# A change to a kernel

A Trainium2 kernel in raw Bass. Each change is traced through the code before it is run; then its result is given, and at the end why.

## The inputs

From the reference program:

~~~python
D_MODEL = 1024
BATCH = 1
SEQ = 128
DEPTH = 2
DEC_BATCH = 1
DEC_SEQ = 512
PAST_LEN = 128
GRID_W = 64
MIX_WIDTH = D_MODEL
CONV_CH = D_MODEL // 4
HYENA_CH = D_MODEL // 4
FOURIER_CH = D_MODEL // 4
HEAD_DIM = 64
N_Q_HEADS = (D_MODEL // 4) // HEAD_DIM
N_KV_HEADS = N_Q_HEADS // 2
Q_PER_KV = N_Q_HEADS // N_KV_HEADS
ATT_CH = N_Q_HEADS * HEAD_DIM
IN_COLS = 2 * CONV_CH + 3 * HYENA_CH + FOURIER_CH + (N_Q_HEADS + 2 * N_KV_HEADS) * HEAD_DIM
CONV_WIDTH = 31
SHORT_WIDTH = 3
HYENA_ORDER = 2
HYENA_EMB = 33
HYENA_FFN = 64
HYENA_DECAY_TARGET = 1e-2
HYENA_FAST_PCT = 0.3
HYENA_SLOW_PCT = 1.5
HYENA_SHIFT = 0.05
WINDOW = 128
ATT_BLOCK = 128
ROPE_BASE = 10000.0
N_GROUPS = 4
EXPERTS_PER_GROUP = 8
N_EXPERTS = N_GROUPS * EXPERTS_PER_GROUP
TOP_K = 2
D_EXPERT = 256
MOE_BLOCK = 256
N_MOD = 6
EPS = 1e-6
NEG_INF = -1e30
kernel_name = "hybrid_prefix_diffusion_trunk_step"
~~~

The reference program's inputs, by name, type and shape:

~~~text
x_prompt: float32 [1, 128, 1024]
x_sample: float32 [1, 512, 1024]
cache_k: float32 [1, 2, 128, 2, 64]
cache_v: float32 [1, 2, 128, 2, 64]
c: float32 [1, 1024]
c_ctx: float32 [1024]
ada_w: float32 [2, 1024, 6144]
ada_b: float32 [2, 6144]
norm1_g: float32 [2, 1024]
norm2_g: float32 [2, 1024]
w_in: float32 [2, 1024, 2048]
conv_dw_w: float32 [2, 31, 256]
conv_dw_b: float32 [2, 256]
conv_ln_g: float32 [2, 256]
conv_ln_b: float32 [2, 256]
hy_short_w: float32 [2, 3, 768]
hy_short_b: float32 [2, 768]
hy_fw1: float32 [2, 33, 64]
hy_fb1: float32 [2, 64]
hy_freq1: float32 [2, 64]
hy_fw2: float32 [2, 64, 64]
hy_fb2: float32 [2, 64]
hy_freq2: float32 [2, 64]
hy_fw3: float32 [2, 64, 1024]
hy_fb3: float32 [2, 1024]
hy_d: float32 [2, 2, 256]
attn_sink: float32 [2, 4]
w_out: float32 [2, 1024, 1024]
router_coarse_w: float32 [2, 1024, 4]
router_coarse_b: float32 [2, 4]
router_fine_w: float32 [2, 1024, 32]
router_fine_b: float32 [2, 32]
exp_gate: float32 [2, 32, 1024, 256]
exp_up: float32 [2, 32, 1024, 256]
exp_down: float32 [2, 32, 256, 1024]
norm_f_g: float32 [1024]
~~~

## The kernel

This version passes the check below. Parts that the changes do not touch are left out, as marked.

~~~python
import numpy as np
import concourse.bass as bass
from concourse import mybir
from contextlib import ExitStack
F32 = mybir.dt.float32
I32 = mybir.dt.int32
U32 = mybir.dt.uint32
ALU = mybir.AluOpType
ACT = mybir.ActivationFunctionType
AX = mybir.AxisListType
P = 128
D = 1024
KC = D // P
LS, LP = 512, 128
T = LS + LP
NT = T // P
DEPTH = 2
CH = 256
# ... lines 19 to 23 left out
HD = 64
NG, EPG, NE, FE = 4, 8, 32, 256
TOPK = 2
SLOTS = 2
# ... lines 28 to 34 left out
NBLK = -(-(NE + NOVER) // SLOTS) * SLOTS
NSTAT = NE - 2 * SLOTS
# ... lines 37 to 42 left out
def constants():
# ... lines 44 to 66 left out
    lo, hi = np.log(1e-2) / 1.5, np.log(1e-2) / 0.3
    for L in (LS, LP):
# ... lines 69 to 71 left out
        rows = np.exp(-t * np.abs(np.linspace(lo, hi, CH))[None]) + 0.05
# ... lines 73 to 96 left out
def trunk(nc, io, out):
    ctx = ExitStack()
    with ctx:
        def sem(name):
            return ctx.enter_context(nc.semaphore(name))
        def sb(name, shape, dt=F32):
            return ctx.enter_context(nc.sbuf_tensor(name, shape, dt))
        def at(base, off, *dims):
            n = int(np.prod(dims))
            v = base[:, off:off + n]
            if len(dims) == 1:
                return v
            names = "abcde"[:len(dims)]
            return v.rearrange("p (" + " ".join(names) + ") -> p " + " ".join(names),
                               **{x: d for x, d in zip(names[1:], dims[1:])})
        X = sb("X", [P, NT, D])
        hT = sb("hT", [P, KC, T])
        yT = sb("yT", [P, KC, T])
# ... lines 115 to 126 left out
        ident, ones, mean_c, rot, tri, mask_l, mask_r = [sq[:, i, :] for i in range(7)]
        pick = sq[:, 7:11, :]
        iota = sb("iota", [P, P + NT * TOPK + 1])
        epsc = sb("epsc", [P, 1])
# ... lines 131 to 136 left out
        stat = sb("stat", [P, 3, 2, NT])
# ... lines 138 to 151 left out
        ckT = sb("ckT", [P, P])
        ast = sb("ast", [P, 2, 8, 4])
        rnorm = sb("rnorm", [P, 2, 4])
        wgt_ = sb("wgt", [P, 2, NT])
        wgt = [wgt_[:, q, :] for q in range(2)]
        work = sb("work", [P, 8192])
        hflat = hT[:, :, :].rearrange("p k t -> p (k t)")
        yflat = yT[:, :, :].rearrange("p k t -> p (k t)")
# ... lines 160 to 165 left out
        crs = at(work, CW + 2 * GW + 2 * CONV, CONV)
        crn = at(work, CW + 2 * GW + 3 * CONV, CONV)
        fX = at(work, 8192 - 3840, NT, CH)
        qraw = at(work, 8192 - 2560, 2, T)
        kraw = at(work, 8192 - 1280, T)
        vtok = at(work, 8192 - 640, NT, P)
        qrope = at(work, 0, 2, LS)
        krope = at(work, 1024, LS)
        prob = at(work, 1536, 4, 512)
        probT = at(work, 3584, 4, 512)
        u = ([yT[:, 2 + c, :] for c in range(2)] + [at(ring[:, 5, :], i * T, T) for i in range(3)]
             + [fw3_[:, 0:T]])
        zs = at(work, 3840, NT, CH)
        ctmp = at(work, 5120, 2, 2, 2, CH)
        ez = at(work, 7168, 2, 2, CH)
        zpm = at(work, 0, 2, 2, 2, CH)
        kspec = at(hflat, 0, 2, NT, CH)
        yspec = at(hflat, 2560, 2, NT, CH)
        feo = at(yflat, 0, 2, 2, 2, CH)
        fA = at(yflat, 2560, 2, 2, T)
# ... lines 186 to 192 left out
        ek = [at(iflat, 1024, 2, 2, CH), at(hflat, 0, 2, 2, CH)]
        evod = [at(b, 2560, NT, 2, CH) for b in (yflat, hflat)]
        knew = at(yflat, 0, 2, NT, CH)
        ftime = [at(iflat, 0, 2, 2, CH), at(work, 3072, 2, 2, CH)]
        fabs = [at(work, 3712, 2, 2, CH), at(work, 4096, 2, 2, CH)]
        fsum = [at(work, 4736, 2, 2, CH), at(work, 5120, 2, 2, CH)]
        FB = 6
# ... lines 200 to 206 stand in the diff
        g2b = at(yflat, 3072, 2, D)
        xg = at(work, 0, SLOTS, HALF)
        xe = at(work, 1024, SLOTS, 4, 2 * BR)
        ye = at(work, 2048, SLOTS, HALF)
# ... lines 211 to 218 stand in the diff
            R[0] += int(np.prod(dims))
            return at(yflat, o, *dims)
        ohs = at(work, 6144, 2 * NT, P)
        lg = at(work, 7424, NT, 36)
        ebt = at(work, 2 * D, NE, NE)
# ... lines 224 to 235 left out
        before = rt(NT + 1, NE)
# ... lines 237 to 262 left out
        ps = ctx.enter_context(nc.psum_tensor("ps", [P, 8, 512], F32))
# ... lines 264 to 276 left out
        w_full = [sem(f"w_full{b}") for b in range(4)]
# ... lines 278 to 285 left out
        st_sq = sem("st_sq")
        st_rt = sem("st_rt")
        st_dg = sem("st_dg")
        xn_ok = sem("xn_ok")
        hm_act = sem("hm_act")
        n_mm = sem("n_mm")
# ... lines 292 to 317 left out
        at_s = sem("at_s")
        at_max = sem("at_max")
        at_exp = sem("at_exp")
        at_t = sem("at_t")
        at_te = sem("at_te")
        at_pv = sem("at_pv")
        at_o = sem("at_o")
        yd_ok = sem("yd_ok")
        hy_lay = sem("hy_lay")
        hy_phase = sem("hy_phase")
        hy_sine = sem("hy_sine")
        hy_f = sem("hy_f")
# ... lines 330 to 339 left out
        k_out = sem("k_out")
# ... lines 341 to 370 left out
        ro_w = sem("ro_w")
# ... lines 372 to 396 left out
        d_y = sem("d_y")
        d_ye = sem("d_ye")
        nop = sem("nop")
        over_range = range(d_wg[0].num, nop.num + 1)
# ... lines 401 to 410 stand in the diff
        per_layer = {s.num: n for s, n in (
            (a_used, 24), (row_ev, 3), (ada_t, 3), (mods_ok, 8), (par_ev, 3),
            (fpar_in, 128), (par_in, 224),
            (st_sq, 10), (st_rt, 10), (st_dg, 10), (n_mm, 20), (h_act, 10), (h_dve, 10),
            (cv_mm, 4), (cv_sig, 3), (cv_glu, 2), (cv_tap, 2 * TAPS),
            (ln_mm, 1), (ln_ctr, 2), (ln_sq, 2), (ln_var, 1), (ln_rt, 2), (ln_out, 2), (ya_ok, 4),
            (fo_x, 5), (fo_xe, 5), (fo_a, 6), (fo_ae, 6), (fo_ac, 4), (fo_be, 2), (fo_b, 2), (yc_ok, 2),
            (at_mm, 5), (at_ev, 8), (at_rot, 3), (at_rope, 3), (kv_out, 32), (at_s, 20), (at_max, 5), (at_exp, 20),
            (at_t, 20), (at_te, 20), (at_pv, 5), (at_o, 20), (yd_ok, 5),
            (hy_lay, 3), (hy_phase, 2), (hy_sine, 2), (hy_f, 10), (hy_raw, 10), (hy_abs, 10), (hy_eo, 10), (hy_norm, 2),
            (hy_rn, 2), (hy_k, 6), (hy_es, 4), (hy_kd, 4), (hy_ke, 2), (hy_sum, 14), (k_out, 32), (k_in, 32),
            (hy_u, 7), (hy_u1, 7), (hy_uc, 7), (hy_zt, 4), (hy_z, 4), (hy_dz, 4), (hy_fz, 6), (hy_ez, 4),
            (hy_y0, 2), (hy_yp, 2), (hy_y, 4), (hy_inv, 4), (hy_zn, 4),
            (gb_mm, 8), (gb_ev, 8), (wo_mm, 10), (x_mid, 20), (hs_mm, 10), (hs_ev, 10),
            (hs_st[0], 48), (hs_st[1], 32), (ro_mm, 5), (ro_sub, 2), (ro_exp, 2), (ro_oh, 1), (ro_rank, 1), (ro_tab, 1),
            (ro_1h, 1), (ro_tm, 1), (ro_tok, 1), (ro_w, 1),
            (wg_full[0], 16 * NSTAT), (wg_full[1], 16 * NSTAT), (wd_full[0], 8 * NSTAT), (wd_full[1], 8 * NSTAT),
# ... lines 428 to 435 stand in the diff
        def wbuf(j, *dims):
            return at(ring[:, j % 4, :], 0, *dims)
        def w_count(l, j):
            return 16 * (2 + 3 * l + j // 4) + 16 * ((j % 4 == 3) * l + (j == OUT_U + 3))
        apos = [(4, 5, 0, 1, 2, 3)[p] if p < 6 else 4 if 24 <= p < 32 else 4 + p % 2 for p in range(24 * DEPTH)]
        def abuf(p, *dims):
            return at(ring[:, apos[p], :], 0, *dims)
        def a_sem(p):
            return w_full[apos[p]] if apos[p] < 4 else a_full[apos[p] - 4]
# ... lines 445 to 449 left out
        def norm_event(l, n, t):
            return 10 * l + 5 * n + t
# ... lines 452 to 458 left out
        def filter_parameters(eng, l):
            for dst, src in (
# ... lines 461 to 469 left out
                eng.dma_start(dst, src).then_inc(fpar_in, 16)
        @block.sync
        def _(sp):
            def table(dst, name, done):
                full = dst[:, :] if len(dst.shape) == 2 else dst[:, :, :]
                sp.dma_start(full, io["c_" + name]).then_inc(done, 16)
# ... lines 476 to 481 left out
            def in_unit(l, j):
                lo, n, k0, k1 = {0: (0, 512, 0, 4), 1: (0, 512, 4, 8), 2: (1280, 256, 0, 8), 3: (1536, 512, 0, 4),
                                 4: (1536, 512, 4, 8), 5: (512, 256, 0, 8), 6: (768, 256, 0, 8), 7: (1024, 256, 0, 8)}[j]
                if j in (4, 5):
                    sp.wait_ge(cv_mm, nth(l, cv_mm, 4))
                elif j == 6:
                    sp.wait_ge(fo_x, nth(l, fo_x, 5))
                elif j == 7:
                    sp.wait_ge(at_mm, nth(l, at_mm, 5))
                elif l == 0:
                    sp.wait_ge(a_used, 3 + j)
                w = io["w_in"][l].rearrange("(k p) n -> p k n", p=P)
                sp.dma_start(wbuf(j, k1 - k0, n), w[:, k0:k1, lo:lo + n]).then_inc(w_full[j % 4], 16)
            def out_unit(l, j):
                if j == 0:
                    sp.wait_ge(at_mm, nth(l, at_mm, 5))
                else:
                    sp.wait_ge(hy_u, nth(l, hy_u, 2 * j + 1))
                if j == 3:
                    w = io["w_out"][l][3 * CH:4 * CH, :].rearrange("(g r d) n -> g d r n", g=2, r=2)
                    for g in range(2):
                        sp.dma_start(wbuf(OUT_U + j, 2, D)[g * HD:(g + 1) * HD], w[g]).then_inc(w_full[j % 4], 16)
                    return
                w = io["w_out"][l].rearrange("(i p) n -> p i n", p=P)
                sp.dma_start(wbuf(OUT_U + j, 2, D), w[:, 2 * j:2 * j + 2, :]).then_inc(w_full[j % 4], 16)
            def spectra(l, o):
                sp.wait_ge(k_out, 16 * (2 * l + o + 1))
# ... lines 509 to 511 left out
            sp.dma_start(X[:, 0:4, :], io["x_sample"][0].rearrange("(t p) d -> p t d", p=P)).then_inc(x_in, 16)
            sp.dma_start(X[:, 4, :], io["x_prompt"][0]).then_inc(x_in, 16)
# ... lines 514 to 517 left out
            for l in range(DEPTH):
# ... lines 519 to 566 left out
                for n in range(NSTAT + SLOTS):
# ... lines 568 to 570 left out
                    elif n == 1:
                        sp.wait_ge(a_used, 24 * DEPTH)
# ... lines 573 to 581 left out
                turns = sp.value_load(nturn[0:1, 0:1], min_val=SLOTS, max_val=(NBLK - NSTAT) // SLOTS)
                with sp.Fori(1, turns) as j:
                    for s in range(SLOTS):
                        e = sp.value_load(ebi[0:1, bass.ds(j * SLOTS + (s + NSTAT), 1)], min_val=0, max_val=NE - 1)
                        sp.wait_ge(d_g, j * SLOTS + (s - 1))
# ... lines 587 to 607 stand in the diff
                    sp.sem_inc(over_clear)
            for t in range(NT):
                sp.wait_ge(y_fin, t + 1)
                dst = out["y_sample"][0, t * P:(t + 1) * P, :] if t < 4 else out["y_prompt"][0]
                sp.dma_start(dst, X[:, t, :]).then_inc(out_st, 16)
            sp.wait_ge(kv_out, 32 * DEPTH)
            sp.wait_ge(out_st, 16 * NT)
        @block.gpsimd
        def _(pool):
            def parameters(l):
                for dst, src in (
# ... lines 619 to 630 left out
                    pool.dma_start(dst, src).then_inc(par_in, 16)
            def router_weights(l):
                for n0, n1, name in ((0, NG, "router_coarse_w"), (NG, NG + NE, "router_fine_w")):
                    pool.dma_start(wr[:, :, n0:n1], io[name][l].rearrange("(k p) n -> p k n", p=P)).then_inc(par_in, 16)
# ... lines 635 to 653 left out
            pool.memset(epsc[:, :], EPS).then_inc(set_up, 1)
# ... lines 655 to 676 left out
            for l in range(DEPTH):
# ... lines 678 to 708 left out
                def scatter_rows(s, rows, done):
                    pool.indirect_dma_start(
                        Y_half, bass.IndirectOffsetOnAxis(ap=rows.bitcast(U32), axis=0), ye[:, s, :], None,
                        bounds_check=2 * T * TOPK - 1, oob_is_err=False).then_inc(done, 16)
# ... lines 713 to 728 left out
                turns = pool.value_load(nturn[0:1, 0:1], min_val=SLOTS, max_val=(NBLK - NSTAT) // SLOTS)
# ... lines 730 to 745 left out
                for s in range(SLOTS):
                    pool.wait_ge(d_xg[s], turns * 16 + 16)
                    pool.sem_inc(nop)
                    pool.wait_ge(d_yout[s], turns * 16 + 16)
                    pool.sem_inc(nop)
# ... lines 751 to 760 stand in the diff
        def _(pe):
            mm = nc.tensor.matmul
            tr = nc.tensor.transpose
# ... lines 764 to 831 left out
            def small_parameters(l):
# ... lines 833 to 835 left out
                for c in range(2):
                    tr(ps[:, b, c * ROWS:(c + 1) * ROWS], prm[:, c * P:(c + 1) * P], ident[0:ROWS, 0:ROWS])
                mm(ps[:, b, 104:144], ones[0:1, :], brow[:, :], start=True, stop=True)
                tr(ps[:, b, 144:272], ckv[:, 0, :], ident).then_inc(hy_lay, 1)
# ... lines 840 to 850 stand in the diff
            pe.wait_ge(c_ready, 1)
            ada(0)
            filter_second(0)
            pe.wait_ge(cond_in, 224)
            for l in range(DEPTH):
                last = tr(ps[:, 4, 64 * l:64 * l + 64], nbrow[l], ident[0:64, 0:64])
# ... lines 857 to 876 left out
            for l in range(DEPTH):
                if l:
                    pe.wait_ge(h_act, norm_event(l, 0, NT))
                    pe.wait_ge(h_dve, norm_event(l, 0, NT))
                else:
                    pe.wait_ge(mods_ok, 3)
                pe.wait_ge(w_full[0], w_count(l, CONV_U))
                pe.wait_ge(w_full[1], w_count(l, CONV_U + 1))
# ... lines 885 to 973 left out
                for j in range(3):
                    pe.wait_ge(w_full[(HY_U + j) % 4], w_count(l, HY_U + j))
# ... lines 976 to 993 left out
                last.then_inc(ln_var, 1)
                hyena_tile(0, 0, 4)
                pe.wait_ge(at_rope, nth(l, at_rope, 3))
                pe.wait_ge(hy_uc, nth(l, hy_uc, 1))
                def scores(i, m):
                    if i > 0:
                        pe.wait_ge(at_exp, nth(l, at_exp, 4 * (i - 1) + m + 3))
                    lo, hi = max(i - 1, 0), min(i + 2, 4)
                    for g in range(2):
                        p0 = HD * g
                        if i < 4:
                            mm(ps[:, 2 * g + m, 0:P], qraw[p0:p0 + HD, m, i * P:(i + 1) * P], ckT[p0:p0 + HD, :],
                               start=True, stop=True)
                        else:
                            mm(ps[:, 2 * g + m, 0:P], qraw[p0:p0 + HD, m, LS:T], kraw[p0:p0 + HD, LS:T],
                               start=True, stop=True).then_inc(at_s, 1)
                    if i < 4:
                        for g in range(2):
                            p0 = HD * g
                            mm(ps[:, 2 * g + m, P:P + (hi - lo) * P], qrope[p0:p0 + HD, m, i * P:(i + 1) * P],
                               krope[p0:p0 + HD, lo * P:hi * P], start=True, stop=True).then_inc(at_s, 1)
                for m in range(2):
                    scores(0, m)
                hyena_tile(0, 4, KC)
                pe.wait_ge(ln_rt, nth(l, ln_rt, 2))
                for i in range(NT):
                    lo, hi = max(i - 1, 0), min(i + 2, 4)
                    nk = 1 + hi - lo if i < 4 else 1
                    for h in range(4):
                        pe.wait_ge(at_o, nth(l, at_o, 4 * i + h + 1))
                        if h >= 2:
                            pe.wait_ge(at_te, nth(l, at_te, 4 * i + h - 1))
                        for t in range(nk):
                            last = tr(ps[:, 4 + h % 2, t * P:(t + 1) * P], prob[:, h, t * P:(t + 1) * P], ident)
                        last.then_inc(at_t, 1)
                        if i + 1 < NT and h >= 2:
                            scores(i + 1, h - 2)
                    hyena_tile(i + 1, 0, 4)
                    pe.wait_ge(at_te, nth(l, at_te, 4 * i + 4))
                    if i > 0:
                        pe.wait_ge(yd_ok, nth(l, yd_ok, i))
                    for t in range(nk):
                        for kv in range(2):
                            if i == 4:
                                v = vtok[:, 4, kv * HD:(kv + 1) * HD]
                            elif t == 0:
                                v = ckv[:, 1, kv * HD:(kv + 1) * HD]
                            else:
                                v = vtok[:, lo + t - 1, kv * HD:(kv + 1) * HD]
                            last = mm(ps[kv * HD:(kv + 1) * HD, 6, 0:2 * P], v, probT[:, 2 * kv:2 * kv + 2, t * P:(t + 1) * P],
                                      start=(t == 0), stop=(t == nk - 1))
                    last.then_inc(at_pv, 1)
                    hyena_tile(i + 1, 4, KC)
                pe.wait_ge(yd_ok, nth(l, yd_ok, NT))
                pe.wait_ge(hy_uc, nth(l, hy_uc, 6))
                for o in range(2):
                    for c in range(2):
                        if o:
                            pe.wait_ge(hy_zn, nth(l, hy_zn, c + 1))
                        for t in range(NT):
                            bank, col = (c, t * P) if t < 4 else (2 + c, 0)
                            last = tr(ps[:, bank, col:col + P], u[c][:, of_tile(t)], ident)
# ... lines 1056 to 1227 left out
                turns = pe.value_load(nturn[0:1, 0:1], min_val=SLOTS, max_val=(NBLK - NSTAT) // SLOTS)
                pe.wait_ge(d_xg[0], 16)
                rows_in(0).then_inc(d_xt, 1)
                with pe.Fori(0, turns) as j:
                    for s in range(SLOTS):
# ... lines 1233 to 1247 left out
                        down(s).then_inc(d_y, 1)
                pe.wait_ge(d_ye, turns * SLOTS + 1)
# ... lines 1250 to 1259 left out
        @block.scalar
        def _(act):
# ... lines 1262 to 1269 stand in the diff
                act.wait_ge(st_sq, e + 1)
                A(stat[:, 1, n, t:t + 1], stat[:, 0, n, t:t + 1], ACT.Sqrt, bias=epsc[:, :], scale=1.0 / D).then_inc(st_rt, 1)
            def modulate(l, n, t, bank):
                e = norm_event(l, n, t)
                g = 0 if t < 4 else 1
                act.wait_ge(n_mm, 2 * e + 1)
                for i in range(4):
                    last = A(hT[:, i, t * P:(t + 1) * P], ps[:, bank, i * P:(i + 1) * P], ACT.Identity,
                             scale=gain[:, l, n, i, g:g + 1], bias=mods[:, l, 2 * n, i, g:g + 1])
                last.then_inc(h_act, 1)
            def ada_rows(l, b):
                act.wait_ge(a_used, 24 * l + 8 * b + 8)
                r0, r1 = ((0, P), (64, P), (0, 64))[b]
                A(adarow[r0:r1, :], ps[r0:r1, 5, :], ACT.Copy).then_inc(row_ev, 1)
# ... lines 1284 to 1292 left out
            def filter_even(l, o, f):
# ... lines 1294 to 1297 left out
                A(ek[l][:, f, :, :], ps[:, FB, :].rearrange("p (q c) -> p q c", q=2), ACT.Copy).then_inc(hy_es, 1)
            def filter_store(l, o):
                fo = 2 * l + o
                if fo:
                    act.wait_ge(k_out, 16 * fo)
                act.wait_ge(hy_k, 3 * fo + 3)
                A(knew[:, :, 4, :], ps[:, FB, :].rearrange("p (q c) -> p q c", q=2), ACT.Copy).then_inc(hy_ke, 1)
                act.wait_ge(hy_ke, fo + 1)
                act.wait_ge(hy_kd, 2 * (fo + 1))
                act.dma_start(K_dram[fo], knew.rearrange("p q t c -> p (q t c)")).then_inc(k_out, 16)
            for q, name in enumerate(("c", "c_ctx")):
                act.dma_start(c_raw[:, q, :], (io["c"][0], io["c_ctx"])[q].rearrange("(p k) -> p k", k=KC)).then_inc(x_in, 16)
# ... lines 1310 to 1347 left out
            for l in range(DEPTH):
# ... lines 1349 to 1391 left out
                A(vtok[:, 0:4, :], ps[:, 6, :].rearrange("p (t c) -> p t c", t=4), ACT.Copy).then_inc(at_ev, 1)
                act.wait_ge(at_mm, nth(l, at_mm, 5))
                A(vtok[:, 4, :], ps[:, 7, P:2 * P], ACT.Copy)
                A(kvo[:, :, :], ps[:, 7, 0:256].rearrange("p (q c) -> p q c", q=2), ACT.Copy).then_inc(at_ev, 1)
                for c in range(2):
                    act.wait_ge(fo_b, nth(l, fo_b, c + 1))
                    A(fm[:, c, 0:LS], ps[:, 3 + c, :], ACT.Copy)
                    A(fm[:, c, LS:T], ps[:, 5 + c, 0:LP], ACT.Copy).then_inc(fo_be, 1)
# ... lines 1400 to 1403 left out
                for m in range(6):
                    last = A(u[m][:, LS:T], ps[:, (3, 6)[m // 4], m % 4 * P:(m % 4 + 1) * P], ACT.Identity,
                             scale=tap(m, 1), bias=tap(m, 3))
                last.then_inc(hy_u1, 1)
                act.wait_ge(ln_var, l + 1)
                A(crs[:, 0:LS], ps[:, 5, :], ACT.Sqrt, bias=epsc[:, :]).then_inc(ln_rt, 1)
                A(crs[:, LS:CONV], ps[:, 4, 0:CONV - LS], ACT.Sqrt, bias=epsc[:, :]).then_inc(ln_rt, 1)
# ... lines 1411 to 1416 left out
                def exponentials(i):
                    nk = (3, 4, 4, 3, 1)[i]
                    act.wait_ge(at_max, nth(l, at_max, i + 1))
                    A(ast[:, i % 2, 3, :], ast[:, i % 2, 2, :], ACT.Exp)
                    for h in range(4):
                        if i > 0:
                            act.wait_ge(at_t, nth(l, at_t, 4 * (i - 1) + h + 1))
                        A(prob[:, h, 0:nk * P], ps[:, h, 0:nk * P], ACT.Exp, bias=ast[:, i % 2, 1, h:h + 1], scale=HD ** -0.5,
                          accum_out=ast[:, i % 2, 4, h:h + 1]).then_inc(at_exp, 1)
                def middle_tap(m):
                    act.wait_ge(hy_u, nth(l, hy_u, m + 2))
                    A(u[m][:, 0:LS], ps[:, 7, :], ACT.Identity, scale=tap(m, 1), bias=tap(m, 3)).then_inc(hy_u1, 1)
# ... lines 1429 to 1431 left out
                for i in range(NT):
                    nk = (3, 4, 4, 3, 1)[i]
                    for h in range(4):
                        act.wait_ge(at_t, nth(l, at_t, 4 * i + h + 1))
                        if i > 0 and h == 0:
                            act.wait_ge(at_pv, nth(l, at_pv, i))
                        A(probT[:, h, 0:nk * P], ps[:, 4 + h % 2, 0:nk * P], ACT.Copy).then_inc(at_te, 1)
                    if i + 1 < NT:
                        exponentials(i + 1)
                    middle_tap(i + 1)
                    act.wait_ge(at_pv, nth(l, at_pv, i + 1))
                    A(yT[:, 6:8, i * P:(i + 1) * P], ps[:, 6, 0:2 * P].rearrange("p (q t) -> p q t", q=2), ACT.Copy) \
                        .then_inc(yd_ok, 1)
                for o in range(2):
                    for c in range(2):
                        act.wait_ge(hy_zt, nth(l, hy_zt, 2 * o + c + 1))
                        A(zs[:, 0:4, c * P:(c + 1) * P], ps[:, c, :].rearrange("p (t c) -> p t c", t=4), ACT.Copy)
                        A(zs[:, 4, c * P:(c + 1) * P], ps[:, 2 + c, 0:P], ACT.Copy).then_inc(hy_z, 1)
                    for f in range(2):
                        act.wait_ge(hy_fz, nth(l, hy_fz, 3 * o + 2 + f))
                        A(ez[:, f, :, :], ps[:, 2 * f, :].rearrange("p (q c) -> p q c", q=2), ACT.Copy).then_inc(hy_ez, 1)
                def gate_rows(r, dst):
                    for h in range(2):
                        for g in range(2):
                            act.wait_ge(gb_mm, nth(l, gb_mm, 4 * r + 2 * h + g + 1))
                            A(dst[:, g, HALF * h:HALF * h + HALF], ps[:, (0, 1, 2, 6)[2 * h + g], :], ACT.Copy).then_inc(gb_ev, 1)
# ... lines 1458 to 1461 left out
                def store_rows(t):
                    for q in range(2):
# ... lines 1464 to 1466 left out
                        A(htok[:, t % 2, :].rearrange("p (b k a) -> p k a b", b=KC, k=KC)[:, 4 * q:4 * q + 4, :, :],
                          ps[:, 2 + q, :].rearrange("p (k a b) -> p k a b", k=4, b=KC), ACT.Copy).then_inc(hs_ev, 1)
                    act.wait_ge(hs_ev, nth(l, hs_ev, 2 * t + 2))
                    act.dma_start(H_dram[t * P:(t + 1) * P, :], htok[:, t % 2, :]).then_inc(hs_st[t % 2], 16)
                for t in range(NT):
                    act.wait_ge(x_mid, nth(l, x_mid, 4 * t + 4))
                    if t >= 2:
                        act.wait_ge(n_mm, 2 * norm_event(l, 1, t - 2) + 2)
# ... lines 1475 to 1497 left out
                for n in range(NSTAT):
# ... lines 1499 to 1507 left out
                    A(ye[:, s, :], ps[:, 3, :], ACT.Copy).then_inc(ye_ok, 1)
# ... lines 1509 to 1528 left out
                turns = act.value_load(nturn[0:1, 0:1], min_val=SLOTS, max_val=(NBLK - NSTAT) // SLOTS)
                act.wait_ge(d_xt, 1)
                rows_out(0).then_inc(d_xe, 1)
                with act.Fori(0, turns) as j:
                    for s in range(SLOTS):
# ... lines 1534 to 1537 left out
                        act.wait_ge(d_y, j * SLOTS + (s + 1))
                        act.wait_ge(d_yout[s], j * 16 + 16)
# ... lines 1540 to 1562 stand in the diff
            chain = [0]
            def step(ins):
                chain[0] += 1
                ins.then_inc(dchain, 1)
                dve.wait_ge(dchain, chain[0])
            def bc(ap, n):
                return ap.rearrange("p (a b) -> p a b", b=1).to_broadcast([P, ap.shape[1], n])
            def row(ap, n):
                return ap.rearrange("p (b a) -> p b a", b=1).to_broadcast([P, n, ap.shape[1]])
            def root(l, n, t):
                e = norm_event(l, n, t)
                dve.wait_ge(st_rt, e + 1)
                return V.reciprocal(stat[:, 2, n, t:t + 1], stat[:, 1, n, t:t + 1])
            def modulate(l, n, t, bank):
                e = norm_event(l, n, t)
                g = 0 if t < 4 else 1
                dve.wait_ge(n_mm, 2 * e + 2)
                for i in range(4):
                    last = V.tensor_scalar(hT[:, 4 + i, t * P:(t + 1) * P], ps[:, bank, i * P:(i + 1) * P],
                                           gain[:, l, n, 4 + i, g:g + 1], mods[:, l, 2 * n, 4 + i, g:g + 1], ALU.mult, ALU.add)
                last.then_inc(h_dve, 1)
            def add_bias(l, slot_, part, src):
                V.tensor_tensor(mods[:, l, slot_, :, :], src, bc(nb[:, l, part, :], 2), ALU.add).then_inc(mods_ok, 1)
            def norm_gain(l, n, ready):
                dve.wait_ge(mods_ok, nth(l, mods_ok, ready))
                V.scalar_tensor_tensor(out=gain[:, l, n, :, :], in0=mods[:, l, 2 * n + 1, :, :], scalar=1.0,
                                       in1=bc(nb[:, l, 6 + n, :], 2), op0=ALU.add, op1=ALU.mult).then_inc(mods_ok, 1)
# ... lines 1590 to 1681 left out
            for l in range(DEPTH):
# ... lines 1683 to 1717 left out
                for m in range(3):
                    src, dst = (qraw[:, m, 0:LS], qrope[:, m, :]) if m < 2 else (kraw[:, 0:LS], krope[:, :])
# ... lines 1720 to 1722 left out
                    V.tensor_tensor(dst, dst, ps[:, m, :], ALU.add).then_inc(at_rope, 1)
# ... lines 1724 to 1745 left out
                step(V.reciprocal(crn[:, :], crs[:, :]))
                for c in range(2):
                    V.tensor_tensor(acc[:, c, :], acc[:, c, :], crn[:, :], ALU.mult).then_inc(ln_out, 1)
                sink = bcast[:, 0:4]
                def divide(i):
                    nk = (3, 4, 4, 3, 1)[i]
                    for a in (0, 2):
                        dve.wait_ge(at_exp, nth(l, at_exp, 4 * i + a + 2))
                        step(V.tensor_tensor(ast[:, i % 2, 6, a:a + 2], ast[:, i % 2, 3, a:a + 2], ast[:, i % 2, 4, a:a + 2],
                                             ALU.add))
                        step(V.reciprocal(ast[:, i % 2, 7, a:a + 2], ast[:, i % 2, 6, a:a + 2]))
                        for h in (a, a + 1):
                            V.tensor_scalar(prob[:, h, 0:nk * P], prob[:, h, 0:nk * P], ast[:, i % 2, 7, h:h + 1], None,
                                            ALU.mult).then_inc(at_o, 1)
                def maximum(i):
                    nk = (3, 4, 4, 3, 1)[i]
                    dve.wait_ge(at_s, nth(l, at_s, 4 * (i + 1)))
                    if 1 <= i < 4:
                        step(V.tensor_tensor(ps[:, 0:4, P:2 * P], ps[:, 0:4, P:2 * P], row(mask_l, 4), ALU.add))
                    if i < 3:
                        step(V.tensor_tensor(ps[:, 0:4, (nk - 1) * P:nk * P], ps[:, 0:4, (nk - 1) * P:nk * P],
                                             row(mask_r, 4), ALU.add))
                    step(V.tensor_reduce(ast[:, i % 2, 0, :], ps[:, 0:4, 0:nk * P], AX.X, ALU.max))
                    step(V.scalar_tensor_tensor(out=ast[:, i % 2, 5, :], in0=ast[:, i % 2, 0, :], scalar=HD ** -0.5, in1=sink,
                                                op0=ALU.mult, op1=ALU.max))
                    V.tensor_scalar(ast[:, i % 2, 1, :], ast[:, i % 2, 5, :], -1.0, None, ALU.mult)
                    V.tensor_tensor(ast[:, i % 2, 2, :], sink, ast[:, i % 2, 5, :], ALU.subtract).then_inc(at_max, 1)
                maximum(0)
                outer_taps(0)
                divide(0)
                for i in range(NT):
                    if i + 1 < NT:
                        maximum(i + 1)
                        divide(i + 1)
                    outer_taps(i + 1)
                dve.wait_ge(yd_ok, nth(l, yd_ok, NT))
                for o in range(2):
                    for c in range(2):
                        dve.wait_ge(hy_zt, nth(l, hy_zt, 2 * o + c + 1))
# ... lines 1785 to 1932 left out
                V.tensor_tensor(wgt[1][:, :], wgt[0][:, :], emx[:, :], ALU.mult).then_inc(ro_w, 1)
# ... lines 1934 to 1962 left out
                turns = dve.value_load(nturn[0:1, 0:1], min_val=SLOTS, max_val=(NBLK - NSTAT) // SLOTS)
                with dve.Fori(0, turns) as j:
                    for s in range(SLOTS):
# ... lines 1966 to 1968 left out
                        dve.wait_ge(d_ht, i)
# ... lines 1970 to 2000 stand in the diff
          "exp_down norm_f_g").split()
OUTPUTS = {"y_prompt": (1, LP, D), "y_sample": (1, LS, D), "state_k": (1, DEPTH, LP, 2, HD),
           "state_v": (1, DEPTH, LP, 2, HD)}
def program(nc, arrays):
    io = {}
    for name, a in arrays.items():
        io[name] = nc.dram_tensor("in_" + name, a.shape, mybir.dt.from_np(a.dtype), kind="ExternalInput").ap()
# ... lines 2008 to 2018 left out
~~~

## The check

Each version is built for the chip and then run in the instruction-level simulator with its race detector on. The run must end, and the outputs must be finite and agree with the reference within bounds. A version can fail by a data race, a semaphore race, a deadlock, NaN or inf, wrong values, a read of memory that it has not written, or a refusal by the build. The simulator fills memory that was never written with NaN and refuses most reads of bytes that still belong to an earlier tile.

## Change 1, to the kernel above

~~~diff
--- before.py
+++ after.py
@@ -200,7 +200,6 @@
         adarow = at(work, 7168, HALF)
         nbrow = [at(work, 5760 + l * P, P)[0:8 * KC, :] for l in range(DEPTH)]
         xn = [at(work, 2048, D), at(work, 6144, D)]
-        ynew = [at(yflat, q * D, D) for q in range(2)]
         g1b = at(work, 0, 2, D)
         rtmp = at(work, 3072, 2, HALF)
         htok = at(work, 4096, 2, D)
@@ -211,8 +210,8 @@
         sg = at(work, 6144, SLOTS, FE)
         hid = at(work, 6656, SLOTS, FE)
         he = at(work, 7168, SLOTS, 2, BR)
-        ycomb = at(work, 0, 4, TOPK, D)
-        nfb = at(yflat, 0, D)
+        ycomb = [at(work, 2 * D * t, TOPK, D) for t in range(NT - 1)] + [at(yflat, 0, TOPK, D)]
+        nfb = at(hflat, 0, D)
         R = [0]
         def rt(*dims):
             o = R[0]
@@ -401,10 +400,9 @@
         assert len(over_range) == 19, "the semaphores of the overflow loop lie in one range"
         over_done = sem("over_done")
         over_clear = sem("over_clear")
-        yc_in = [sem(f"yc_in{b}") for b in range(4)]
+        yc_in = [sem(f"yc_in{t}") for t in range(NT)]
         yc_first = sem("yc_first")
         yc_sum = sem("yc_sum")
-        yc_gate = sem("yc_gate")
         x_new = sem("x_new")
         out_st = sem("out_st")
         y_fin = sem("y_fin")
@@ -428,8 +426,7 @@
             (xg_in[0], 8 * NSTAT), (xg_in[1], 8 * NSTAT), (y_out[0], 8 * NSTAT - 16), (y_out[1], 8 * NSTAT - 16),
             (xt_mm, NSTAT), (xe_ok, NSTAT), (g_mm, NSTAT), (sg_ok, NSTAT), (hm_ok, NSTAT), (ht_mm, NSTAT),
             (he_ok, NSTAT), (y_mm, NSTAT), (ye_ok, NSTAT),
-            (yc_in[0], 32), (yc_in[1], 16), (yc_in[2], 16), (yc_in[3], 16),
-            (yc_first, 5), (yc_sum, 5), (yc_gate, 3), (x_new, 5))}
+            *((s, 16) for s in yc_in), (yc_first, 5), (yc_sum, 10), (x_new, 5))}
         def nth(l, s, n):
             return per_layer[s.num] * l + n
         CONV_U, FOUR_U, ATT_U, HY_U, OUT_U = 0, 2, 3, 5, 8
@@ -587,21 +584,19 @@
                         expert(s, gate[l * NE + e], up[l * NE + e], d_wg[s])
                         sp.wait_ge(d_y, j * SLOTS + (s - 1))
                         sp.dma_start(ring[:, 3 * s + 2, :], down[l * NE + e]).then_inc(d_wd[s], 16)
-                if l + 1 < DEPTH:
-                    sp.wait_ge(d_y, turns * SLOTS)
-                    in_unit(l + 1, 0)
-                    in_unit(l + 1, 1)
-                else:
-                    sp.wait_ge(ro_w, l + 1)
+                if l + 1 == DEPTH:
                     sp.dma_start(nfb, io["norm_f_g"].rearrange("(a d) -> a d", a=1).to_broadcast([P, D])).then_inc(tab_in, 16)
+                sp.wait_ge(ro_w, l + 1)
+                sp.wait_ge(k_out, 16 * 2 * DEPTH)
                 for s in range(SLOTS):
                     sp.wait_ge(y_out[s], nth(l + 1, y_out[s], 0))
                     sp.wait_ge(d_yout[s], turns * 16 + 16)
                 yrow = Y_dram.rearrange("(t p k) d -> t p (k d)", p=P, k=TOPK)
                 for t in range(NT):
-                    if t >= 4:
-                        sp.wait_ge(st_sq, norm_event(l + 1, 0, t - 4) + 1)
-                    sp.dma_start(ycomb[:, t % 4, :, :].rearrange("p k d -> p (k d)"), yrow[t]).then_inc(yc_in[t % 4], 16)
+                    sp.dma_start(ycomb[t].rearrange("p k d -> p (k d)"), yrow[t]).then_inc(yc_in[t], 16)
+                if l + 1 < DEPTH:
+                    in_unit(l + 1, 0)
+                    in_unit(l + 1, 1)
                 if l + 1 < DEPTH:
                     sp.wait_ge(over_done, 4 * (l + 1))
                     sp.sem_clear(over_range)
@@ -751,10 +746,6 @@
                 if l + 1 < DEPTH:
                     pool.dma_reset(over_range)
                     pool.sem_inc(over_done)
-                for t in (0, 1, 3):
-                    g = 0 if t < 4 else 1
-                    pool.wait_ge(yc_sum, nth(l, yc_sum, t + 1))
-                    pool.tensor_tensor(ycomb[:, t % 4, 0, :], ycomb[:, t % 4, 0, :], g2b[:, g, :], ALU.mult).then_inc(yc_gate, 1)
             pool.wait_ge(par_in, 224 * DEPTH)
             pool.wait_ge(fpar_in, 128 * DEPTH)
         @block.tensor
@@ -840,11 +831,11 @@
             def columns_of_x(l, n, t, banks):
                 e = norm_event(l, n, t)
                 pe.wait_ge(xn_ok, e + 1)
-                rows = ynew if l and n == 0 else xn
+                rows = ycomb[t][:, 1, :] if l and n == 0 else xn[t % 2]
                 for q in range(2):
                     for i in range(4):
                         k, dst = 4 * q + i, ps[:, banks[q], i * P:(i + 1) * P]
-                        last = tr(dst, rows[t % 2][:, k * P:(k + 1) * P], ident)
+                        last = tr(dst, rows[:, k * P:(k + 1) * P], ident)
                     last.then_inc(n_mm, 1)
             pe.wait_ge(const_in, 32)
             filter_first(0)
@@ -1262,8 +1253,8 @@
             A = nc.scalar.activation
             def scaled_rows(l, n, t):
                 act.wait_ge(st_dg, norm_event(l, n, t) + 1)
-                rows = ynew if l and n == 0 else xn
-                A(rows[t % 2], X[:, t, :], ACT.Copy, scale=stat[:, 2, n, t:t + 1]).then_inc(xn_ok, 1)
+                rows = ycomb[t][:, 1, :] if l and n == 0 else xn[t % 2]
+                A(rows, X[:, t, :], ACT.Copy, scale=stat[:, 2, n, t:t + 1]).then_inc(xn_ok, 1)
             def statistics(l, n, t, out_):
                 e = norm_event(l, n, t)
                 A(out_, X[:, t, :], ACT.Square, accum_out=stat[:, 0, n, t:t + 1]).then_inc(st_sq, 1)
@@ -1540,23 +1531,23 @@
                         A(ye[:, s, :], ps[:, 3, :], ACT.Copy).then_inc(d_ye, 1)
                 if l + 1 < DEPTH:
                     act.sem_inc(over_done)
+                A(stat[:, 1, 0, 0:1], epsc[:, :], ACT.Sqrt)
                 act.wait_ge(ro_w, l + 1)
-                for t in range(NT + 3):
+                def weigh(t):
+                    act.wait_ge(yc_in[t], nth(l, yc_in[t], 16))
+                    A(ycomb[t][:, 0, :], ycomb[t][:, 0, :], ACT.Copy, scale=wgt[0][:, t:t + 1]).then_inc(yc_first, 1)
+                weigh(0)
+                weigh(1)
+                for t in range(NT + 2):
+                    if t + 2 < NT:
+                        weigh(t + 2)
+                    if l + 1 < DEPTH and 1 <= t <= NT:
+                        scaled_rows(l + 1, 0, t - 1)
+                    if l + 1 < DEPTH and t >= 2:
+                        modulate(l + 1, 0, t - 2, (4, 6)[t % 2])
                     if t < NT:
-                        act.wait_ge(yc_in[t % 4], nth(l, yc_in[t % 4], 16 * (t // 4 + 1)))
-                        A(ycomb[:, t % 4, 0, :], ycomb[:, t % 4, 0, :], ACT.Copy, scale=wgt[0][:, t:t + 1]).then_inc(yc_first, 1)
-                    if 1 <= t <= NT:
-                        act.wait_ge(x_new, nth(l, x_new, t))
-                        statistics(l + 1, 0, t - 1, ycomb[:, (t - 1) % 4, 1, :])
-                    if l + 1 < DEPTH:
-                        if 2 <= t < NT + 2:
-                            if t == 2:
-                                act.wait_ge(k_out, 32 * (l + 2))
-                            if t >= 4:
-                                act.wait_ge(n_mm, 2 * norm_event(l + 1, 0, t - 4) + 2)
-                            scaled_rows(l + 1, 0, t - 2)
-                        if t >= 3:
-                            modulate(l + 1, 0, t - 3, (4, 6)[(t - 3) % 2])
+                        act.wait_ge(x_new, nth(l, x_new, t + 1))
+                        statistics(l + 1, 0, t, ycomb[t][:, 1, :])
         @block.vector
         def _(dve):
             V = nc.vector
@@ -1970,31 +1961,31 @@
                         V.tensor_copy(he[:, s, :, :].rearrange("p k t -> p (k t)"), ps[:, 2, 0:2 * BR]).then_inc(d_he, 1)
                 if l + 1 < DEPTH:
                     dve.sem_inc(over_done)
-                for t in range(NT + 3):
+                for t in range(NT + 2):
                     if t < NT:
                         dve.wait_ge(yc_first, nth(l, yc_first, t + 1))
-                        V.scalar_tensor_tensor(out=ycomb[:, t % 4, 0, :], in0=ycomb[:, t % 4, 1, :], scalar=wgt[1][:, t:t + 1],
-                                               in1=ycomb[:, t % 4, 0, :], op0=ALU.mult, op1=ALU.add).then_inc(yc_sum, 1)
-                        if t in (2, 4):
-                            dve.wait_ge(yc_sum, nth(l, yc_sum, t + 1))
-                            step(V.tensor_tensor(ycomb[:, t % 4, 0, :], ycomb[:, t % 4, 0, :], g2b[:, t // 4, :], ALU.mult))
+                        V.scalar_tensor_tensor(out=ycomb[t][:, 0, :], in0=ycomb[t][:, 1, :], scalar=wgt[1][:, t:t + 1],
+                                               in1=ycomb[t][:, 0, :], op0=ALU.mult, op1=ALU.add).then_inc(yc_sum, 1)
                     if 1 <= t <= NT:
+                        if l + 1 < DEPTH:
+                            root(l + 1, 0, t - 1).then_inc(st_dg, 1)
+                        else:
+                            step(root(DEPTH, 0, t - 1))
+                    if t < NT:
+                        dve.wait_ge(yc_sum, nth(l, yc_sum, 2 * t + 1))
+                        V.tensor_tensor(ycomb[t][:, 0, :], ycomb[t][:, 0, :], g2b[:, t // 4, :], ALU.mult).then_inc(yc_sum, 1)
+                    if l + 1 < DEPTH:
+                        if t >= 2:
+                            modulate(l + 1, 0, t - 2, (5, 7)[t % 2])
+                    elif 1 <= t <= NT:
                         i = t - 1
-                        if i in (0, 1, 3):
-                            dve.wait_ge(yc_gate, nth(l, yc_gate, (0, 1, 3).index(i) + 1))
-                        V.tensor_tensor(X[:, i, :], X[:, i, :], ycomb[:, i % 4, 0, :], ALU.add).then_inc(x_new, 1)
-                    if l + 1 < DEPTH:
-                        if 2 <= t < NT + 2:
-                            root(l + 1, 0, t - 2).then_inc(st_dg, 1)
-                        if t >= 3:
-                            modulate(l + 1, 0, t - 3, (5, 7)[(t - 3) % 2])
-                    elif 2 <= t < NT + 2:
-                        i = t - 2
-                        step(root(DEPTH, 0, i))
                         if i == 0:
                             dve.wait_ge(tab_in, 128)
                         V.scalar_tensor_tensor(out=X[:, i, :], in0=X[:, i, :], scalar=stat[:, 2, 0, i:i + 1], in1=nfb,
                                                op0=ALU.mult, op1=ALU.mult).then_inc(y_fin, 1)
+                    if t < NT:
+                        dve.wait_ge(yc_sum, nth(l, yc_sum, 2 * t + 2))
+                        V.tensor_tensor(X[:, t, :], X[:, t, :], ycomb[t][:, 0, :], ALU.add).then_inc(x_new, 1)
 INPUTS = ("x_prompt x_sample cache_k cache_v c c_ctx ada_w ada_b norm1_g norm2_g w_in conv_dw_w conv_dw_b "
           "conv_ln_g conv_ln_b hy_short_w hy_short_b hy_fw1 hy_fb1 hy_freq1 hy_fw2 hy_fb2 hy_freq2 hy_fw3 hy_fb3 "
           "hy_d attn_sink w_out router_coarse_w router_coarse_b router_fine_w router_fine_b exp_gate exp_up "
~~~

### Trace

1. The hunks in order.
 - `ynew` is removed.
 - `ycomb` becomes five buffers: work 0, 2048, 4096 and 6144, and yflat 0..2048. `nfb` moves from yflat 0 to hflat 0.
 - `yc_in` goes from 4 to 5 semaphores and `yc_gate` disappears.
 - The per-layer counts become yc_in 16 each and yc_sum 10.
 - sync: `nfb` loads before the `ro_w` wait, a `k_out` wait is added, five loads go without a buffer wait, and `in_unit` moves behind them.
 - Pool's gate multiplies are gone.
 - PE and Act take rows from `ycomb[t][:, 1, :]`.
 - Act: a dummy Sqrt into `stat[:, 1, 0, 0:1]`, `weigh`, and a new stagger.
 - DVE: all gate multiplies and a new stagger.

2. Space and semaphores. The last work buffer ends at 6144 + 2048 = 8192, the size of `work`. `ycomb[4]` ends at yflat 2048, below `g2b` at 3072..5120. Semaphores are +1 and -1. `over_range` was created earlier, so its assertion of 19 is untouched.

3. Can `ycomb[4]` overwrite live yflat data? Its older tenants include `knew` (0..2560) and the router tables from `rt`.
 - `knew` is last read by the store DMAs. sync waits `k_out` at 16 * 2 * 2 = 64, all four stores complete.
 - The old Act line `act.wait_ge(k_out, 32 * (l + 2))` also asked for 64 at l=0, after Act had issued those stores. So the new wait needs nothing that Act issues later.
 - Tables used by the overflow loops precede `d_yout[s] >= turns * 16 + 16`. The last scatter needs `ye`, which needs PE, Act and DVE inside their loops. The `value_load` of each stands before its loop.
 - `wgt` is its own tensor and is complete at `ro_w`.

4. Is `nfb` at hflat 0 too early, being issued before `wait_ge(ro_w)`? In layer 1, hT is read by PE for the router and for the H rows. sync has by then read `nturn`, which is router output, and has passed `d_y` and expert waits that follow those PE instructions in order. PE matmuls complete in program order, as the Trainium skill's TensorE page states. No `modulate(l + 1, 0, ...)` runs when l + 1 == DEPTH, so nothing rewrites hflat after the load. DVE reads it after `tab_in` 128, a count the change leaves alone.

5. The removed `d_y` wait before `in_unit(l + 1, 0)`. The later `d_yout` wait implies scatter, then `d_ye`, then `d_y`, so ring slots 0 and 1 are free. The in-units still come before the `over_done` wait, and nothing in the handshake needs them.

6. The `yc_in` counts. Layer l waits for 16l + 16, with one DMA per layer on each. Layer 1's DMA is issued long after Act has waited for layer 0's. Each in-flight buffer has its own semaphore, so no mixed increments arise.

7. First trips, l=0.
 - Act: `weigh(0)`, `weigh(1)`, then at t=0 `weigh(2)`, wait `x_new` 1, statistics of tile 0.
 - DVE t=0: waits `yc_first` 1, sum (yc_sum 1), waits 1, multiply (2), waits 2, adds into X (x_new 1). Act proceeds.
 - DVE t=1: sum (3), `root(0)` waits `st_rt` from Act's t=0 statistics, `st_dg`, multiply (4), x_new 2.
 - Act t=1: `weigh(3)`, `scaled_rows(0)` on that `st_dg`, then x_new 2. No cycle.

8. Middle and last trips.
 - Act t=3: `scaled_rows(2)`, then `modulate(1)`, then statistics of tile 3. DVE t=3: root of tile 2, multiply, `modulate(1)`, X add. `modulate(1)` needs only the transposes of tile 1, whose rows Act wrote at t=2.
 - A PE wait for the release of tile 0's banks before tile 2 would be met by the t=2 `modulate(0)` calls on both engines.
 - At t=5 tile 4's root and rows come with `modulate(3)`, and at t=6 `modulate(4)`. `range(NT + 2)` ends there.
 - Banks: tile t-2 with `(4, 6)[t % 2]` has the same parity as before, likewise 5 and 7. PE's call site is left out.

9. yc_sum by number: 2t+1 after the sum, 2t+2 after the multiply, waited as such; layer 1 adds 10. The last DVE value is 10 at t=4, matching the table. `g2b[:, t // 4, :]` picks 0 for tiles 0..3 and 1 for tile 4. Act wrote g2b before `yc_first`, so DVE's read is ordered.

10. Overwrites of the second half of `ycomb[t]`. DVE reads `[:, 1, :]` in the sum, before x_new. Act's Square writes it after x_new, and `scaled_rows` writes after `st_dg`, which is reached only through `st_sq` and `st_rt`. Each pair has a semaphore between. PE reads after `xn_ok`. With one buffer per tile, the dropped `n_mm` wait at t >= 4 has no reuse to guard.

11. The dummy Sqrt writes `stat[:, 1, 0, 0:1]`. Could DVE still be reading that cell from this layer's first norm? Act passed `st_dg` for event 10l in `scaled_rows`, behind DVE's reciprocal. Act's real Sqrt comes after Act's own `st_sq` wait, which the FIFO queue places behind the dummy. Both operands are [P, 1] in SBUF, and `epsc` was written at set-up.

12. Last layer. The final product at t reads X of tile t-1. Was the add finished? `step(root(...))` waits `st_rt`, which follows Act's statistics, which followed `x_new`. Act's read of X is ordered before the in-place write by the same chain. `y_fin` then lets sync store. At t=5 tile 4 is finished, so five `y_fin` in all.

13. Pool's removed waits. Pool now enters layer 1 after its `d_yout` waits rather than after yc_sum 4. Whether it writes work or yflat early in the layer is left out. The old waits did not cover the statistics writes into work of tiles 3 and 4, so any such write over those bytes needed a wait of its own even then.

14. Row lifetimes. In layer 1 rows now lie in work until the transposes end, where earlier they lay in yflat. DVE's `modulate(4)` waits `n_mm` 2e + 2, covering all transposes before DVE writes work. Act waits for 2e + 1 only, but its layer outputs follow later PE products. PE starts the projections after `h_act` and `h_dve`. Layer 0's rows `xn` also lie in work, so the layer body already tolerates rows there, though only in 2048..3072 and 6144..7168. An unseen halo or table write elsewhere in work is the remaining doubt.

15. Weighing. No printed line yields a cycle, an unordered pair or a changed value; the arithmetic per tile is the same. The riskiest new access is the load into yflat 0..2048, closed by `sp.wait_ge(k_out, 16 * 2 * DEPTH)` with the `d_yout` waits. Next is PE's read of rows in work, closed by DVE's `n_mm` wait as far as the lines show. The forecast is a pass, with a race on an unseen early write of work as the likeliest failure.

Verdict before the run: it passes the check (chance of passing: 80 in 100).

### Result

The version passed the check.

## Why change 1 passed

A near version failed with a semaphore race:

~~~text
SemaphoreRace: Activation (I-6929) waits for semaphore $247 yc_in0 >= 16, which can be met by SP (I-416) (incremented it to 16) and also by SP (I-420) (incremented it to 32): on hardware the wait may pass after either.
~~~

From that version to this one (the hunks that bear on the fault; 12 others are left out):

~~~diff
--- before.py
+++ after.py
@@ -403,5 +401,5 @@
         over_done = sem("over_done")
         over_clear = sem("over_clear")
-        yc_in = [sem(f"yc_in{b}") for b in range(4)]
+        yc_in = [sem(f"yc_in{t}") for t in range(NT)]
         yc_first = sem("yc_first")
         yc_sum = sem("yc_sum")
@@ -429,6 +427,5 @@
             (xt_mm, NSTAT), (xe_ok, NSTAT), (g_mm, NSTAT), (sg_ok, NSTAT), (hm_ok, NSTAT), (ht_mm, NSTAT),
             (he_ok, NSTAT), (y_mm, NSTAT), (ye_ok, NSTAT),
-            (yc_in[0], 32), (yc_in[1], 16), (yc_in[2], 16), (yc_in[3], 16),
-            (yc_first, 5), (yc_sum, 10), (x_new, 5))}
+            *((s, 16) for s in yc_in), (yc_first, 5), (yc_sum, 10), (x_new, 5))}
         def nth(l, s, n):
             return per_layer[s.num] * l + n
@@ -592,5 +594,5 @@
                 yrow = Y_dram.rearrange("(t p k) d -> t p (k d)", p=P, k=TOPK)
                 for t in range(NT):
-                    sp.dma_start(ycomb[t].rearrange("p k d -> p (k d)"), yrow[t]).then_inc(yc_in[t % 4], 16)
+                    sp.dma_start(ycomb[t].rearrange("p k d -> p (k d)"), yrow[t]).then_inc(yc_in[t], 16)
                 if l + 1 < DEPTH:
                     in_unit(l + 1, 0)
@@ -1533,5 +1535,5 @@
                 act.wait_ge(ro_w, l + 1)
                 def weigh(t):
-                    act.wait_ge(yc_in[t % 4], nth(l, yc_in[t % 4], 16 * (t // 4 + 1)))
+                    act.wait_ge(yc_in[t], nth(l, yc_in[t], 16))
                     A(ycomb[t][:, 0, :], ycomb[t][:, 0, :], ACT.Copy, scale=wgt[0][:, t:t + 1]).then_inc(yc_first, 1)
                 weigh(0)
~~~

The change lets all five combine loads go out with no wait between them. It removes `if t >= 4: sp.wait_ge(st_sq, norm_event(l + 1, 0, t - 4) + 1)`. In the old kernel that wait kept tile 4's load behind Act's Square of tile 0, and so behind Act's `yc_in` wait for tile 0. Two loads could therefore share `yc_in[0]` (count 32).

What keeps the new version right is `yc_in = [sem(f"yc_in{t}") for t in range(NT)]`. With it go `.then_inc(yc_in[t], 16)`, the wait `nth(l, yc_in[t], 16)` and the table entry `*((s, 16) for s in yc_in)`. Each load has its own semaphore, with one 16 per layer.

The near version has the same unguarded loads but indexes `yc_in[t % 4]`. Tiles 0 and 4 then both raise `yc_in0`. The message shows this: the wait for >= 16 can be met by I-416 (to 16) or by I-420 (to 32). I-416 is likely tile 0's load and I-420 tile 4's, four issues later.

The rule behind the message: an increment that a wait did not count must be ordered after that wait or after the increments that the wait counted; tile 4's load was ordered after neither. The DMA skill page gives the chip reason. Engines finish independently, so two DMAs in flight on one semaphore can fill the count before the first has landed. It asks for one semaphore per in-flight slot. The near version on a chip: not run.

The trace in hindsight. The forecast was right. Step 6 decided it: "Each in-flight buffer has its own semaphore, so no mixed increments arise". Step 7 rightly found no cycle.

Step 14 is false in "In layer 1 rows now lie in work". Only tiles 0 to 3 do; tile 4's row is `ycomb[4][:, 1, :]`, at yflat 1024 to 2048.

Steps 13 and 14 left open unseen early writes of `work` and Pool's earlier entry into layer 1. The pass settles both for the simulator, not for the chip. Step 8 rested on PE's left-out call site. Step 9 says Act wrote `g2b`, but the printed lines show only `gate_rows(r, dst)`, not the call. Step 3's claim about the last reads of the `rt` tables also rests on left-out lines.

To carry over. When a change gives DMA loads more buffers and drops the wait between them, check that the semaphores grow with the loads in flight where a wait counts only some of them, and that waits and per-layer counts follow the same index.
